# A change to a kernel

A Trainium2 kernel in Tile. Each change is traced through the code before it is run; then its result is given, and at the end why.

## The inputs

From the reference program:

~~~python
D_MODEL = 2048
BATCH = 1
SEQ = 256
DEPTH = 1
POOL_WIDTH = D_MODEL // 2
POOL_WINDOWS = (2, 4, 8, 16)
N_POOL_GROUPS = len(POOL_WINDOWS)
POOL_GROUP = POOL_WIDTH // N_POOL_GROUPS
N_Q_HEADS = 16
N_KV_HEADS = 4
GROUP = N_Q_HEADS // N_KV_HEADS
HEAD_DIM = D_MODEL // N_Q_HEADS
NSA_WIDTH = N_Q_HEADS * HEAD_DIM
KV_WIDTH = N_KV_HEADS * HEAD_DIM
CMP_BLOCK = 32
CMP_STRIDE = 16
CMP_HIDDEN = 2 * HEAD_DIM
SEL_BLOCK = 64
N_SEL = 16
WINDOW = 512
Q_BLOCK = 128
ROPE_THETA = 10000.0
EPS = 1e-6
NEG = -1e30
FORCE = 1e6
N_BRANCHES = 2
IN_SPLITS = (POOL_WIDTH, POOL_WIDTH, NSA_WIDTH, KV_WIDTH, KV_WIDTH, KV_WIDTH, KV_WIDTH,
             KV_WIDTH, KV_WIDTH, NSA_WIDTH, 3 * N_Q_HEADS)
D_IN = sum(IN_SPLITS)
kernel_name = "hybrid_pool_nsa_gated_block"
_drawn_inputs = setup_inputs
def setup_inputs(seed: int = 0) -> dict:
    key = jax.random.key(seed)
    ks = jax.random.split(key, 20)
    f32 = jnp.float32
    nrm = lambda k, shape, fan: jax.random.normal(k, shape, f32) * (fan ** -0.5)
    L = DEPTH
    return {
        "x": jax.random.normal(ks[0], (BATCH, SEQ, D_MODEL), f32),
        "norm_w": 1.0 + 0.05 * jax.random.normal(ks[1], (L, D_MODEL), f32),
        "w_in": nrm(ks[2], (L, D_MODEL, D_IN), D_MODEL),
        "pool_mix": nrm(ks[3], (L, N_POOL_GROUPS, POOL_GROUP, POOL_GROUP), POOL_GROUP),
        "pool_scale": 1.0 + 0.1 * jax.random.normal(ks[4], (L, POOL_WIDTH), f32),
        "cmp_pe_k": 0.1 * jax.random.normal(ks[5], (L, CMP_BLOCK, HEAD_DIM), f32),
        "cmp_w1_k": nrm(ks[6], (L, CMP_BLOCK, HEAD_DIM, CMP_HIDDEN), CMP_BLOCK * HEAD_DIM),
        "cmp_w2_k": nrm(ks[7], (L, CMP_HIDDEN, HEAD_DIM), CMP_HIDDEN),
        "cmp_pe_v": 0.1 * jax.random.normal(ks[8], (L, CMP_BLOCK, HEAD_DIM), f32),
        "cmp_w1_v": nrm(ks[9], (L, CMP_BLOCK, HEAD_DIM, CMP_HIDDEN), CMP_BLOCK * HEAD_DIM),
        "cmp_w2_v": nrm(ks[10], (L, CMP_HIDDEN, HEAD_DIM), CMP_HIDDEN),
        "w_pool_out": nrm(ks[11], (L, POOL_WIDTH, D_MODEL), POOL_WIDTH),
        "w_nsa_out": nrm(ks[12], (L, NSA_WIDTH, D_MODEL), NSA_WIDTH),
        "w_merge": nrm(ks[13], (L, D_MODEL, N_BRANCHES * D_MODEL), D_MODEL),
        "b_merge": 0.01 * jax.random.normal(ks[14], (L, N_BRANCHES * D_MODEL), f32),
        "w_out": nrm(ks[15], (L, D_MODEL, D_MODEL), D_MODEL),
        "final_norm_w": 1.0 + 0.05 * jax.random.normal(ks[16], (D_MODEL,), f32),
    }
def setup_inputs(seed=0):
    import zlib
    import numpy as np
    out = dict(_drawn_inputs(seed))
    spreads = {}
    factors = {'cmp_pe_k': 8.0,
     'cmp_w1_k': 3.357,
     'cmp_w2_k': 3.213,
     'cmp_pe_v': 7.552,
     'b_merge': 47.565}
    for name, (base, spread) in spreads.items():
        noise = np.random.default_rng([zlib.crc32(name.encode()), seed]).standard_normal(out[name].shape)
        drawn = base * np.exp(spread * noise) if base else spread * noise
        out[name] = __import__('jax').numpy.asarray(drawn.astype(out[name].dtype))
    for name, factor in factors.items():
        out[name] = (out[name] * factor).astype(out[name].dtype)
    return out
~~~

## The kernel

This version passes the check below.

~~~python
import math
from collections import deque
import numpy as np
import concourse.bass as bass
import concourse.bacc as bacc
import concourse.tile as tile
from concourse import mybir
from concourse.bass_utils import run_bass_kernel_spmd
F32 = mybir.dt.float32
F32R = mybir.dt.float32r
BF16 = mybir.dt.bfloat16
AF = mybir.ActivationFunctionType
OP = mybir.AluOpType
AX = mybir.AxisListType
PSUM = bass.MemoryType.PSUM
D = 2048
S = 256
KT = D // 128
PW = 1024
NQ, NKV, GRP, HD = 16, 4, 4, 128
KVW = NKV * HD
CB, CS, CH = 32, 16, 256
NCMP = (S - CB) // CS + 1
WINDOWS = (2, 4, 8, 16)
EPS = 1e-6
NEG = -1e30
SCALE = HD ** -0.5
NBR = 3 * NQ
U0 = 0
GP0 = U0 + PW
Q0 = GP0 + PW
KC0 = Q0 + D
VC0 = KC0 + KVW
KS0 = VC0 + KVW
VS0 = KS0 + KVW
KW0 = VS0 + KVW
VW0 = KW0 + KVW
GN0 = VW0 + KVW
GB0 = GN0 + D
PCOLS = list(range(U0, U0 + PW)) + list(range(GP0, GP0 + PW)) + list(range(GB0, GB0 + NBR))
PCH = [(0, 420), (420, 840), (840, 1260), (1260, 1680), (1680, 2096)]
CONST = {}
_off = 0
for _n, _w in (("ident", 128), ("m0", 272), ("m1", 272), ("cos", 128), ("sin", 256), ("inval", 1),
               ("pair", 2), ("ccos", 64), ("csin", 128), ("psc", 8), ("pek", 32), ("pev", 32),
               ("w2k", 256), ("w2v", 256)):
    CONST[_n] = (_off, _off + _w)
    _off += _w
NCONST = _off + (_off % 2)
NB = 1056
def tables():
    half = HD // 2
    inv = (10000.0 ** (-np.arange(half, dtype=np.float64) / half)).astype(np.float32)
    def rot(pos):
        ang = (pos.astype(np.float32)[:, None] * inv[None, :]).astype(np.float64)
        return np.cos(ang).astype(np.float32), np.sin(ang).astype(np.float32)
    t = {}
    t["ident"] = np.eye(128, dtype=np.float32)
    q = np.arange(128)
    causal = np.where(q[None, :] <= q[:, None], 0.0, NEG).astype(np.float32)
    n = np.arange(16)
    end = n * CS + CB - 1
    cm = [np.where((end[None, :] <= (i * 128 + q)[:, None]) & (n < NCMP)[None, :], 0.0, NEG).astype(np.float32)
          for i in range(2)]
    t["m0"] = np.concatenate([cm[0], causal, causal], 1)
    t["m1"] = np.concatenate([cm[1], np.zeros((128, 256), np.float32)], 1)
    c, s = rot(np.arange(S))
    t["cos"] = np.concatenate([c[:128], c[128:]], 1)
    t["sin"] = np.concatenate([-s[:128], s[:128], -s[128:], s[128:]], 1)
    t["inval"] = (q < CB - 1).astype(np.float32)[:, None]
    rows = np.arange(128)
    g = (rows % 32) // 16
    t["pair"] = np.stack([g == 0, g == 1], 1).astype(np.float32)
    c, s = rot(np.arange(NCMP) * CS + CB - 1)
    c, s = np.repeat(c, NKV, 0), np.repeat(s, NKV, 0)
    pad = np.zeros((128 - NCMP * NKV, half), np.float32)
    t["ccos"] = np.concatenate([c, pad], 0)
    t["csin"] = np.concatenate([np.concatenate([-s, s], 1), np.concatenate([pad, pad], 1)], 0)
    tt = np.arange(S)
    band = np.zeros((128, 4, 384), np.float32)
    icnt = np.zeros((4, S), np.float32)
    for gi, w in enumerate(WINDOWS):
        cnt = np.minimum(tt + 1, w).astype(np.float32)
        m = ((tt[:, None] <= tt[None, :]) & (tt[:, None] > tt[None, :] - w)).astype(np.float32)
        m -= np.diag(cnt)
        band[:, gi, :256] = m[:128]
        band[:, gi, 256:] = m[128:, 128:]
        icnt[gi] = 1.0 / cnt
    t["band"] = band.reshape(128, 1536)
    t["icnt"] = np.ascontiguousarray(np.broadcast_to(icnt.reshape(1, 1024), (128, 1024)))
    return t
class Unit:
    def __init__(self, n, mm=None, pre=None, post=None):
        self.n, self.mm, self.pre, self.post = n, mm, pre, post
        self.off = 0
def units_of(kind, i):
    if kind == "mix":
        return 2
    return 4 if kind == "po" else 8
def chunk(kind, i=0):
    return [(kind, i, j) for j in range(units_of(kind, i))]
def plan():
    seq = []
    for two in zip(chunk("p", 0), chunk("p", 1)):
        seq += two
    for c in (("p", 2), ("mix", 0), ("p", 3), ("p", 4), ("kc", 0), ("vc", 0)):
        seq += chunk(*c)
    for w, pair in (("w1k", ("ks", "kw")), ("w1v", ("vs", "vw"))):
        big = chunk(pair[0]) + chunk(pair[1])
        for j, u in enumerate(chunk(w)):
            seq += big[2 * j:2 * j + 2] + [u]
    for i in range(4):
        for kind in ("gn", "q", "m", "po"):
            seq += chunk(kind, i)
    for c in (("m", 4), ("m", 5), ("no", 0), ("no", 1), ("m", 6), ("no", 2), ("m", 7), ("no", 3)):
        seq += chunk(*c)
    for i in range(4):
        seq += chunk("wo", i)
    return seq
KVCOL = {"kc": KC0, "vc": VC0, "ks": KS0, "kw": KW0, "vs": VS0, "vw": VW0}
def columns(kind, i):
    if kind == "p":
        return PCOLS[PCH[i][0]:PCH[i][1]]
    if kind in KVCOL:
        return slice(KVCOL[kind], KVCOL[kind] + KVW)
    if kind == "q":
        return slice(Q0 + i * 512, Q0 + i * 512 + 512)
    if kind == "gn":
        return slice(GN0 + i * 512, GN0 + i * 512 + 512)
    return slice(i * 512, i * 512 + 512)
def width(kind, i):
    return PCH[i][1] - PCH[i][0] if kind == "p" else 512
SOURCE = {"m": "w_merge", "po": "w_pool_out", "no": "w_nsa_out", "wo": "w_out"}
def pack_weights(a):
    packed = {}
    for kind, i, j in plan():
        if j:
            continue
        if kind == "mix":
            m = a["pool_mix"].reshape(4, 2, 128, 256).transpose(2, 0, 1, 3).reshape(128, 2, 1024)
            w = m.transpose(1, 0, 2)
        elif kind in ("w1k", "w1v"):
            w = a["cmp_w1_k" if kind == "w1k" else "cmp_w1_v"].reshape(2, 8, 2, 128, CH).transpose(1, 3, 2, 0, 4)
        else:
            w = a[SOURCE.get(kind, "w_in")]
            w = w.reshape(w.shape[-2], w.shape[-1])[:, columns(kind, i)]
            w = w.reshape(w.shape[0] // 256, 2, 128, -1).transpose(0, 2, 1, 3)
        packed[kind, i] = np.ascontiguousarray(w).reshape(w.shape[0], -1)
    return np.concatenate([packed[kind, i][j] for kind, i, j in plan()])
def body(nc, tc, d, out):
    wts, xT, xn, cst, bic, nwt, bmr, fnw = (d[k] for k in ("wts", "xT", "xn", "cst", "bic", "nwt", "bmr", "fnw"))
    sb = tc.alloc_tile_pool(name="sb", bufs=1)
    cp = tc.alloc_tile_pool(name="cp", bufs=1)
    pp = tc.alloc_tile_pool(name="pp", bufs=1, space=PSUM)
    def blk(dt, name):
        return sb.tile([128, NB], dt, tag="B", bufs=NBLK, name=name)
    def half(dt, name):
        return sb.tile([128, 512], dt, tag="H", bufs=NHALF, name=name)
    def small(cols, name, bufs=4):
        return sb.tile([128, cols], F32, tag=f"s{cols}", bufs=bufs, name=name)
    def psum(tag, name):
        return pp.tile([128, 512], F32, tag=tag, bufs={"P": 4, "S": 2, "T": 2}[tag], name=name)
    mm, act, dve, pool = nc.tensor.matmul, nc.scalar.activation, nc.vector, nc.gpsimd
    def split(hi, lo, src, scale=None, eng=None):
        if scale is None:
            act(hi, src, AF.Copy)
            (eng or dve).tensor_tensor(lo, src, hi.bitcast(F32), op=OP.subtract)
        else:
            act(hi, src, AF.Copy, scale=scale)
            dve.scalar_tensor_tensor(lo, src, scale, hi.bitcast(F32), op0=OP.mult, op1=OP.subtract)
    def split4(parts, srcs):
        for (hi, lo), x in zip(parts, srcs):
            act(hi, x, AF.Copy)
        for (hi, lo), x in zip(parts, srcs):
            dve.tensor_tensor(lo, x, hi.bitcast(F32), op=OP.subtract)
    def mm3(o, ah, al, bh, bl, start, stop):
        mm(o, ah, bh, start=start, stop=False)
        mm(o, ah, bl, start=False, stop=False)
        mm(o, al, bh, start=False, stop=stop)
    nw = cp.tile([128, KT], F32, name="nw")
    ct = cp.tile([128, NCONST], F32, name="ct")
    def C(name):
        a, b = CONST[name]
        return ct[:, a:b]
    rstd = cp.tile([128, 2], F32, name="rstd")
    cosr = cp.tile([128, 2, 64], F32, name="cosr")
    sinr = cp.tile([128, 2, 2, 64], F32, name="sinr")
    gates = cp.tile([128, NQ, 2, 3], F32, name="gates")
    ss2 = cp.tile([128, 2, 5], F32, name="ss2")
    lanes = {k: deque() for k in "eacdb"}
    def later(lane, gen):
        lanes[lane].append(gen)
    def advance():
        for qd in lanes.values():
            if qd:
                try:
                    next(qd[0])
                except StopIteration:
                    qd.popleft()
    def rsqrt(r, v):
        t = small(2, "rt")[:, :v.shape[1]]
        act(r, v, AF.Sqrt)
        dve.reciprocal(r, r)
        dve.tensor_tensor(t, r, r, op=OP.mult)
        dve.tensor_tensor(t, t, v, op=OP.mult)
        dve.tensor_scalar(t, t, -0.5, 1.5, op0=OP.mult, op1=OP.add)
        return t
    xh, xl = [], []
    def x_piece(j):
        st = half(F32, f"xs{j}")
        if j == 0:
            nc.scalar.dma_start(nw, nwt)
            nc.scalar.dma_start(st[:, :256], xT[j][:, :256])
            unit_load(0, 0)
            nc.sync.dma_start(st[:, 256:], xT[j][:, 256:])
            unit_load(0, 1)
        else:
            nc.sync.dma_start(st, xT[j])
        if j % 2 == 0:
            xh.append(blk(F32R, f"xh{j}"))
            xl.append(blk(F32R, f"xl{j}"))
        return st
    def x_split(j, st, k):
        kt = 2 * j + k
        o = (kt % 4) * 256
        split(xh[kt // 4][:, o:o + 256], xl[kt // 4][:, o:o + 256], st[:, k * 256:k * 256 + 256],
              scale=nw[:, kt:kt + 1])
    def xs(kt, tok):
        o = (kt % 4) * 256 + tok * 128
        return xh[kt // 4][:, o:o + 128], xl[kt // 4][:, o:o + 128]
    sq = cp.tile([128, 512], F32, name="sq")
    ones = cp.tile([128, 2], F32, name="ones")
    def x_square(j, st):
        if j == 0:
            pool.memset(ones, 1.0)
            act(sq, st, AF.Square)
        else:
            act(st, st, AF.Square)
            pool.tensor_tensor(sq, sq, st, op=OP.add)
    def warm():
        z = half(BF16, "zero")
        dve.memset(z, 0.0)
        ps = psum("T", "warm")
        for _ in range(NWARM):
            mm(ps, z[:, :128], z, start=True, stop=True)
    def norms():
        yield
        ps = psum("T", "nrm")
        for tok in range(2):
            for k in range(2):
                o = k * 256 + tok * 128
                mm(ps[:, tok * 2:tok * 2 + 2], sq[:, o:o + 128], ones, start=k == 0, stop=k == 1)
        v = small(2, "rv")
        dve.tensor_scalar(v, ps[:, :4].rearrange("p (t c) -> p t c", t=2)[:, :, 0], 1.0 / D, EPS,
                          op0=OP.mult, op1=OP.add)
        yield
        t = rsqrt(rstd, v)
        dve.tensor_tensor(rstd, rstd, t, op=OP.mult)
        yield
    def rope_tables():
        for tok in range(2):
            r = rstd[:, tok:tok + 1]
            dve.tensor_scalar(cosr[:, tok], C("cos")[:, tok * 64:tok * 64 + 64], r, None, op0=OP.mult)
            dve.tensor_scalar(sinr[:, tok].rearrange("p a b -> p (a b)"),
                              C("sin")[:, tok * 128:tok * 128 + 128], r, None, op0=OP.mult)
        yield
    uh = [None, None]
    ul = [None, None]
    gpn = [None, None]
    mixw = []
    gpT = []
    yph, ypl = [], []
    def evac_p(i, ps):
        c0, c1 = PCH[i]
        for tok in range(2):
            r = rstd[:, tok:tok + 1]
            a, b = c0, min(c1, PW)
            if a < b:
                if uh[tok] is None:
                    uh[tok], ul[tok] = blk(F32R, f"uh{tok}"), blk(F32R, f"ul{tok}")
                split(uh[tok][:, a:b], ul[tok][:, a:b], ps[tok][:, :b - a], scale=r)
                if b < c1:
                    yield
            a, b = max(c0, PW), min(c1, 2 * PW)
            if a < b:
                if gpn[tok] is None:
                    gpn[tok] = blk(F32, f"gpn{tok}")
                act(gpn[tok][:, a - PW:b - PW], ps[tok][:, a - c0:b - c0], AF.Silu, scale=r)
            a, b = 2 * PW, c1
            if a < b:
                act(gates[:, :, tok, :], ps[tok][:, a - c0:b - c0].rearrange("p (h b) -> p h b", b=3),
                    AF.Sigmoid, scale=r)
            if tok == 0:
                yield
        if i == 2:
            later("a", pool_sums())
        if i == 4:
            later("a", pool_mix())
    plh, pll = [], []
    bt = []
    def pool_load():
        bt.extend(blk(F32, f"bt{k}") for k in range(3))
        for k, w in enumerate((1024, 512, 1024)):
            nc.sync.dma_start(bt[k][:, :w], bic[k][:, :w])
    def pool_bands():
        r1 = blk(F32R, "r1")
        r2 = blk(F32R, "r2")
        act(r1[:, :1024], bt[0][:, :1024], AF.Copy)
        act(r2[:, :512], bt[1][:, :512], AF.Copy)
        bt[:2] = [r1, r2]
        yield
    def pool_sums():
        r1, r2, ic = bt
        bt.clear()
        yield
        t = None
        for j in range(9):
            if j:
                split(plh[-1][:, o], pll[-1][:, o], t, eng=pool)
            if j == 8:
                break
            g = j // 2
            ps = psum("T", f"pp{j}")[:, :256]
            c = slice(j * 128, j * 128 + 128)
            mm(ps, uh[0][:, c], r1[:, g * 256:g * 256 + 256], start=True, stop=False)
            mm(ps, ul[0][:, c], r1[:, g * 256:g * 256 + 256], start=False, stop=False)
            mm(ps[:, 128:], uh[1][:, c], r2[:, g * 128:g * 128 + 128], start=False, stop=False)
            mm(ps[:, 128:], ul[1][:, c], r2[:, g * 128:g * 128 + 128], start=False, stop=True)
            t = half(F32, f"pt{j}")[:, :256]
            dve.tensor_tensor(t, ps, ic[:, g * 256:g * 256 + 256], op=OP.mult)
            if j % 4 == 0:
                plh.append(blk(F32R, f"plh{j}"))
                pll.append(blk(F32R, f"pll{j}"))
            o = slice((j % 4) * 256, (j % 4) * 256 + 256)
            yield
    def pool_mix():
        yield
        for j in range(8):
            ps = psum("T", f"gt{j}")
            for tok in range(2):
                nc.tensor.transpose(ps[:, tok * 128:tok * 128 + 128], gpn[tok][:, j * 128:j * 128 + 128], C("ident"))
            if j % 4 == 0:
                gpT.append(blk(F32, f"gpT{j}"))
            act(gpT[-1][:, (j % 4) * 256:(j % 4) * 256 + 256], ps[:, :256], AF.Copy, scale=C("psc")[:, j:j + 1])
            if j % 2:
                yield
        t = None
        for j in range(9):
            if j:
                split(yph[-1][:, o], ypl[-1][:, o], t, eng=pool)
            if j == 8:
                break
            g, dt = divmod(j, 2)
            ps = psum("T", f"mz{j}")[:, :256]
            for c2 in range(2):
                k = g * 2 + c2
                wh, wl = mixw[k // 4]
                o = (k % 4) * 256 + dt * 128
                ah, al = wh[:, o:o + 128], wl[:, o:o + 128]
                o = (k % 4) * 256
                mm3(ps, ah, al, plh[k // 4][:, o:o + 256], pll[k // 4][:, o:o + 256], c2 == 0, c2 == 1)
            t = half(F32, f"yt{j}")[:, :256]
            o = slice((j % 4) * 256, (j % 4) * 256 + 256)
            dve.tensor_tensor(t, ps, gpT[j // 4][:, o], op=OP.mult)
            if j % 4 == 0:
                yph.append(blk(F32R, f"yph{j}"))
                ypl.append(blk(F32R, f"ypl{j}"))
            yield
    KTt = [blk(F32R, f"KT{h}") for h in range(NKV)]
    Vt = {}
    cst_ = {}
    vstk = cp.tile([96, NKV, 128], F32R, name="vstk")
    def kth(h, a, b):
        return KTt[h][:, a:b], KTt[h][:, 528 + a:528 + b]
    def rope(ps, tok, name):
        a, b = half(F32, name + "a"), half(F32, name + "b")
        v = ps.rearrange("p (h e c) -> p h e c", h=4, e=2)
        bv = b.rearrange("p (h e c) -> p h e c", h=4, e=2)
        cb = cosr[:, tok][:, None, :].to_broadcast([128, 8, 64])
        dve.tensor_tensor(a.rearrange("p (h c) -> p h c", c=64), ps.rearrange("p (h c) -> p h c", c=64), cb, op=OP.mult)
        for e in range(2):
            sbv = sinr[:, tok, e][:, None, :].to_broadcast([128, 4, 64])
            dve.tensor_tensor(bv[:, :, e], v[:, :, 1 - e], sbv, op=OP.mult)
        pool.tensor_tensor(a, a, b, op=OP.add)
        return a
    def evac_ck(kind, ps):
        nat = []
        for tok in range(2):
            t = half(F32, f"{kind}n{tok}")
            act(t, ps[tok], AF.Copy, scale=rstd[:, tok:tok + 1])
            nat.append(t)
            if tok == 0:
                yield
        later("c", comp_in(kind, nat))
    def comp_in(kind, nat):
        A = [blk(F32, f"{kind}A{i}") for i in range(2)]
        st = [blk(F32R, f"{kind}S{i}") for i in range(4)]
        cst_[kind] = st
        pe = C("pek" if kind == "kc" else "pev")
        for tok in range(2):
            ps = psum("T", f"{kind}t{tok}")
            for h in range(4):
                nc.tensor.transpose(ps[:, h * 128:h * 128 + 128], nat[tok][:, h * 128:h * 128 + 128], C("ident"))
            yield
            pv = ps.rearrange("p (h j r) -> p h j r", h=4, r=16)
            for w in range(2):
                j0, j1 = (0, 8 - tok) if w == 0 else (1 - tok, 8)
                n0 = tok * 8 + j0 - w
                o = A[w][:, :960].rearrange("p (r n h) -> p h n r", r=16, h=4)
                for h in range(4):
                    dve.tensor_tensor(o[:, h, n0:n0 + j1 - j0, :], pv[:, h, j0:j1, :],
                                      pe[:, w * 16:w * 16 + 16][:, None, :].to_broadcast([128, j1 - j0, 16]), op=OP.add)
            yield
        for w in range(2):
            for hf in range(2):
                s = st[w * 2 + hf][:, :960].rearrange("p (r m) -> p r m", m=120)
                a = A[w][:, hf * 480:hf * 480 + 480].rearrange("p (r m) -> p r m", m=60)
                split(s[:, :, :60], s[:, :, 60:], a, eng=pool)
            yield
    def mm_w1(kind, j, ps, hl):
        wh, wl = hl
        st = cst_["kc" if kind == "w1k" else "vc"]
        for k in range(2):
            r = 2 * j + k
            for w in range(2):
                s = st[w * 2 + r // 8][:, (r % 8) * 120:(r % 8) * 120 + 120]
                o = k * 512 + w * 256
                mm(ps[:120, :256], s, wh[:, o:o + 256], start=(r == 0 and w == 0), stop=False)
                mm(ps[:120, :256], s, wl[:, o:o + 256], start=False, stop=(r == 15 and w == 1))
    def comp_out(kind, ps):
        sfx = kind[-1]
        t = half(F32, f"c{sfx}o")
        act(t[:120, :256], ps[:120, :256], AF.Copy)
        yield
        yield
        pt = psum("T", f"c{sfx}t")
        for f in range(2):
            nc.tensor.transpose(pt[:, f * 120:f * 120 + 120], t[:120, f * 128:f * 128 + 128], C("ident")[:120, :120])
        pv = pt[:, :240].rearrange("p (f a m) -> p f a m", f=2, a=2)
        t1 = half(F32, f"c{sfx}1")
        h1 = t1[:, :120].rearrange("p (f m) -> p f m", f=2)
        act(h1, pv[:, :, 0], AF.Copy)
        dve.tensor_tensor(h1, pv[:, :, 1], h1, op=OP.add)
        yield
        w2 = C("w2" + sfx)
        if sfx == "k":
            act(h1, h1, AF.Silu)
            yield
            yield
            po = psum("T", "cko")
            for f in range(2):
                mm(po[:60, :128], h1[:, f], w2[:, f * 128:f * 128 + 128], start=f == 0, stop=f == 1)
            kr = half(F32, "ckr")
            x = po[:60, :128]
            cb = C("ccos")[:60, None, :].to_broadcast([60, 2, 64])
            dve.tensor_tensor(kr[:60, :128].rearrange("p (e c) -> p e c", e=2), x.rearrange("p (e c) -> p e c", e=2), cb,
                              op=OP.mult)
            for e in range(2):
                dve.tensor_tensor(kr[:60, 128 + e * 64:192 + e * 64], x[:, 64 - e * 64:128 - e * 64],
                                  C("csin")[:60, e * 64:e * 64 + 64], op=OP.mult)
            dve.tensor_tensor(kr[:60, :128], kr[:60, :128], kr[:60, 128:256], op=OP.add)
            yield
            yield
            pt = psum("T", "ckT")
            nc.tensor.transpose(pt[:, :60], kr[:60, :128], C("ident")[:60, :60])
            pv = pt[:, :60].rearrange("p (n h) -> p h n", h=4)
            split4([kth(h, 0, 15) for h in range(4)], [pv[:, h] for h in range(4)])
            for h in range(4):
                hi, lo = kth(h, 15, 16)
                dve.memset(hi.bitcast(F32), 0.0)
                dve.memset(lo.bitcast(F32), 0.0)
            yield
        else:
            hv = half(F32, "cvh")
            hs = blk(F32, "cvs")
            hvv = hv[:, :120].rearrange("p (f n h) -> p f n h", f=2, h=4)
            act(hv[:, :120].rearrange("p (f m) -> p f m", f=2), h1, AF.Silu)
            hsv = hs[:, :768].rearrange("p (f h c n) -> p f h c n", f=2, h=4, n=16)
            dve.memset(hs[:, :768], 0.0)
            for f in range(2):
                for h in range(4):
                    dve.tensor_copy(hsv[:, f, h, :, :15], hvv[:, f, :, h][:, None, :].to_broadcast([128, 6, 15]))
            yield
            yield
            po = psum("T", "cvo")
            for h in range(4):
                for f in range(2):
                    mm(po[:96, h * 128:h * 128 + 128], hs[:, f * 384 + h * 96:f * 384 + h * 96 + 96],
                       w2[:, f * 128:f * 128 + 128], start=f == 0, stop=f == 1)
            vf = vstk.rearrange("p h e -> p (h e)")
            act(vf, po[:96], AF.Copy)
            dve.tensor_tensor(vf[32:64], po[32:64], vf[32:64].bitcast(F32), op=OP.subtract)
            yield
    def evac_k(kind, ps):
        b = 0 if kind == "ks" else 1
        rot = []
        for tok in range(2):
            rot.append(rope(ps[tok], tok, f"{kind}r{tok}"))
            if tok == 0:
                yield
        later("a", keys(kind, b, rot))
    def keys(kind, b, rot):
        yield
        for tok in range(2):
            pt = psum("T", f"{kind}T{tok}")
            for h in range(4):
                nc.tensor.transpose(pt[:, h * 128:h * 128 + 128], rot[tok][:, h * 128:h * 128 + 128], C("ident"))
            a = 16 + tok * 256 + b * 128
            split4([kth(h, a, a + 128) for h in range(4)], [pt[:, h * 128:h * 128 + 128] for h in range(4)])
            if tok == 0:
                yield
    def evac_v(kind, ps):
        b = 0 if kind == "vs" else 1
        for tok in range(2):
            t = Vt[tok, b] = blk(F32R, f"V{tok}{b}")
            split(t[:, :512], t[:, 512:1024], ps[tok], scale=rstd[:, tok:tok + 1])
            if tok == 0:
                yield
    qTt, gnT = {}, {}
    def evac_q(i, ps):
        rot = []
        for tok in range(2):
            rot.append(rope(ps[tok], tok, f"q{i}r{tok}"))
            if tok == 0:
                yield
        later("a", queries(i, rot))
    def queries(i, rot):
        yield
        qTt[i] = (blk(F32R, f"qh{i}"), blk(F32R, f"ql{i}"))
        for tok in range(2):
            pt = psum("T", f"qT{i}{tok}")
            for h in range(4):
                nc.tensor.transpose(pt[:, h * 128:h * 128 + 128], rot[tok][:, h * 128:h * 128 + 128], C("ident"))
            hi, lo = (x[:, :1024].rearrange("p (h t) -> p h t", h=4)[:, :, tok * 128:tok * 128 + 128] for x in qTt[i])
            split(hi, lo, pt.rearrange("p (h t) -> p h t", h=4))
            if tok == 0:
                yield
        for pr in range(2):
            later("b", attend(i, pr))
    def evac_gn(i, ps):
        nat = []
        for tok in range(2):
            t = half(F32, f"gn{i}{tok}")
            act(t, ps[tok], AF.Silu, scale=rstd[:, tok:tok + 1])
            nat.append(t)
        yield
        later("a", gate_t(i, nat))
    def gate_t(i, nat):
        yield
        gnT[i] = blk(F32, f"gnT{i}")
        for tok in range(2):
            pt = psum("T", f"gT{i}{tok}")
            for h in range(4):
                nc.tensor.transpose(pt[:, h * 128:h * 128 + 128], nat[tok][:, h * 128:h * 128 + 128], C("ident"))
            act(gnT[i][:, :1024].rearrange("p (h t) -> p h t", h=4)[:, :, tok * 128:tok * 128 + 128],
                pt.rearrange("p (h t) -> p h t", h=4), AF.Copy)
            yield
    yTt = {}
    def attend(hk, pr):
        nm = f"{hk}{pr}"
        Cn = small(192, f"Cn{nm}", bufs=2)
        Cv = Cn.rearrange("p (i c g n) -> p i c g n", i=2, c=3, g=2)
        P1h, P1l, P0 = blk(F32R, f"P1h{nm}"), blk(F32R, f"P1l{nm}"), blk(F32R, f"P0{nm}")
        v1h, v1l = (x[:, :1024].rearrange("p (k g q) -> p k g q", k=4, g=2) for x in (P1h, P1l))
        v0h, v0l = (P0[:, a:a + 512].rearrange("p (k g q) -> p k g q", k=2, g=2) for a in (0, 512))
        qh, ql = qTt[hk]
        Ss, cfs = {}, {}
        SC = ((0, 0, 272, 0, C("m0")), (1, 0, 272, 272, C("m1")), (1, 272, 528, 544, C("m0")[:, 16:]))
        def scores(g, js):
            hd = pr * 2 + g
            if g not in Ss:
                Ss[g] = blk(F32, f"S{nm}{g}")
            Sg = Ss[g]
            for j in js:
                tok, a, b, o, m = SC[j]
                ps = psum("S", f"S{nm}{g}{j}")[:, :b - a]
                qo = hd * 256 + tok * 128
                kh, kl = kth(hk, a, b)
                mm3(ps, qh[:, qo:qo + 128], ql[:, qo:qo + 128], kh, kl, True, True)
                dve.tensor_tensor(Sg[:, o:o + b - a], ps, m, op=OP.add)
        def probs(g):
            Sg = Ss[g]
            mx = small(6, f"mx{nm}{g}")
            sm = small(6, f"sm{nm}{g}")
            dve.tensor_reduce(mx[:, 1:3], Sg[:, 16:272].rearrange("p (b k) -> p b k", b=2), axis=AX.X, op=OP.max)
            t1 = Sg[:, 288:800].rearrange("p (k b c) -> p b k c", k=2, b=2)
            dve.tensor_reduce(mx[:, 4:6], t1, axis=AX.XY, op=OP.max)
            cc = Sg[:, :544].rearrange("p (i c) -> p i c", i=2)[:, :, :16]
            dve.tensor_reduce(mx.rearrange("p (i b) -> p i b", i=2)[:, :, 0], cc, axis=AX.X, op=OP.max)
            dve.tensor_scalar(mx, mx, -1e29, -SCALE, op0=OP.max, op1=OP.mult)
            cfs[g] = mx, sm
        def expo(g):
            Sg = Ss[g]
            mx, sm = cfs[g]
            for i in range(2):
                for b in range(3):
                    k = i * 3 + b
                    s = part(Sg, i, b)
                    act(s, s, AF.Exp, bias=mx[:, k:k + 1], scale=SCALE, accum_out=sm[:, k:k + 1])
        def part(Sg, i, b):
            if b == 0:
                return Sg[:, i * 272:i * 272 + 16]
            if i == 0:
                return Sg[:, b * 128 - 112:b * 128 + 16]
            return Sg[:, 288:800].rearrange("p (k b c) -> p b k c", k=2, b=2)[:, b - 1]
        def weigh(g):
            Sg, sm = Ss[g], cfs[g][1]
            dve.tensor_tensor(sm[:, 0:1], sm[:, 0:1], C("inval"), op=OP.add)
            dve.reciprocal(sm, sm)
            dve.tensor_tensor(sm, sm, gates[:, hk * 4 + pr * 2 + g].rearrange("p i b -> p (i b)"), op=OP.mult)
            for i in range(2):
                dve.tensor_scalar(Cv[:, i, :, g], part(Sg, i, 0)[:, None, :].to_broadcast([128, 3, 16]),
                                  sm[:, i * 3:i * 3 + 1], None, op0=OP.mult)
                for b in range(1, 3):
                    s = part(Sg, i, b)
                    dve.tensor_scalar(s, s, sm[:, i * 3 + b:i * 3 + b + 1], None, op0=OP.mult)
        def turn1(g):
            Sg = Ss[g]
            p1 = psum("T", f"p1{nm}{g}")
            for k in range(4):
                nc.tensor.transpose(p1[:, k * 128:k * 128 + 128], Sg[:, 288 + k * 128:416 + k * 128], C("ident"))
            split(v1h[:, :, g], v1l[:, :, g], p1.rearrange("p (k q) -> p k q", k=4))
        def turn0(g):
            Sg = Ss[g]
            p0 = psum("T", f"p0{nm}{g}")
            for k in range(2):
                nc.tensor.transpose(p0[:, k * 128:k * 128 + 128], Sg[:, 16 + k * 128:144 + k * 128], C("ident"))
            split(v0h[:, :, g], v0l[:, :, g], p0[:, :256].rearrange("p (k q) -> p k q", k=2))
        if pr == 0:
            yield
            yield
        scores(0, (0, 1))
        yield
        scores(0, (2,))
        probs(0)
        yield
        expo(0)
        yield
        scores(1, (0, 1))
        yield
        scores(1, (2,))
        probs(1)
        yield
        weigh(0)
        expo(1)
        yield
        yield
        turn1(0)
        yield
        turn0(0)
        weigh(1)
        yield
        yield
        turn1(1)
        yield
        turn0(1)
        yield
        pc = psum("T", f"pc{nm}")
        for i in range(2):
            nc.tensor.transpose(pc[:96, i * 128:i * 128 + 128], Cn[:, i * 96:i * 96 + 96], C("ident"))
        Pc = half(F32R, f"Pc{nm}")
        Pv = Pc[:96].rearrange("p (i g q) -> p i g q", i=2, g=2)
        pcv = pc[:96, :256].rearrange("p (i q) -> p i q", i=2)
        for g in range(2):
            act(Pv[:, :, g], pcv, AF.Copy, scale=C("pair")[:96, g:g + 1])
            dve.scalar_tensor_tensor(Pv[64:96, :, g], pcv[64:96], C("pair")[64:96, g:g + 1],
                                     Pv[64:96, :, g].bitcast(F32), op0=OP.mult, op1=OP.subtract)
        later("d", values(hk, pr, Pv, v0h, v0l, v1h, v1l))
    def values(hk, pr, Pv, v0h, v0l, v1h, v1l):
        nm = f"{hk}{pr}"
        yield
        yield
        po = psum("T", f"po{nm}")
        pov = po.rearrange("p (g t) -> p g t", g=2)
        hs = slice(hk * 128, hk * 128 + 128)
        hs2 = slice(512 + hk * 128, 640 + hk * 128)
        for i in range(2):
            o = pov[:, :, i * 128:i * 128 + 128]
            mm(o, vstk[:, hk], Pv[:, i], start=True, stop=False)
            n = 2 * (i + 1)
            vh, vl = (v0h, v0l) if i == 0 else (v1h, v1l)
            for k in range(n):
                V = Vt[k // 2, k % 2]
                mm3(o, V[:, hs], V[:, hs2], vh[:, k], vl[:, k], False, k == n - 1)
        yield
        if pr == 0:
            yTt[hk] = (blk(F32R, f"yh{hk}"), blk(F32R, f"yl{hk}"))
        t = half(F32, f"y{nm}")
        cs = slice(pr * 512, pr * 512 + 512)
        dve.tensor_tensor(t, po, gnT[hk][:, cs], op=OP.mult)
        yield
        split(yTt[hk][0][:, cs], yTt[hk][1][:, cs], t, eng=pool)
    gm = {}
    merged = {}
    mh, ml = [], []
    bbt = {}
    def load_bias(i):
        bbt[i] = half(F32, f"bb{i}")
        nc.sync.dma_start(bbt[i], bmr[:, i * 512:i * 512 + 512].to_broadcast([128, 512]))
    def evac_m(i, ps):
        bb = bbt.pop(i)
        gm[i] = blk(F32, f"gm{i}")
        for tok in range(2):
            t = gm[i][:, tok * 512:tok * 512 + 512]
            dve.scalar_tensor_tensor(t, ps[tok], rstd[:, tok:tok + 1], bb, op0=OP.mult, op1=OP.add)
            yield
        t = gm[i][:, :1024]
        act(t, t, AF.Sigmoid)
    def evac_po(i, ps):
        g = gm.pop(i)
        for tok in range(2):
            if i % 2 == 0:
                merged[tok, i // 2] = blk(F32, f"mg{tok}{i}")
            dve.tensor_tensor(merged[tok, i // 2][:, (i % 2) * 512:(i % 2) * 512 + 512], ps[tok],
                              g[:, tok * 512:tok * 512 + 512], op=OP.mult)
            if tok == 0:
                yield
    def evac_no(i, ps):
        g = gm.pop(4 + i)
        for tok in range(2):
            t = g[:, tok * 512:tok * 512 + 512]
            m = merged[tok, i // 2][:, (i % 2) * 512:(i % 2) * 512 + 512]
            dve.tensor_tensor(t, ps[tok], t, op=OP.mult)
            pool.tensor_tensor(m, m, t, op=OP.add)
            if tok == 0:
                yield
        later("a", merge_t(i))
    def merge_t(i):
        yield
        mh.append(blk(F32R, f"mh{i}"))
        ml.append(blk(F32R, f"ml{i}"))
        for tok in range(2):
            m = merged[tok, i // 2]
            pt = psum("T", f"mT{i}{tok}")
            for h in range(4):
                o = (i % 2) * 512 + h * 128
                nc.tensor.transpose(pt[:, h * 128:h * 128 + 128], m[:, o:o + 128], C("ident"))
            hi, lo = (x[i][:, :1024].rearrange("p (h t) -> p h t", h=4)[:, :, tok * 128:tok * 128 + 128] for x in (mh, ml))
            split(hi, lo, pt.rearrange("p (h t) -> p h t", h=4))
            if tok == 0:
                yield
    fn = []
    ot = {}
    xrt = {}
    vs_ = {}
    def load_res(i):
        if not fn:
            act(small(1, "warm"), rstd[:, :1], AF.Sqrt)
            for k in range(2):
                f = blk(F32, f"fn{k}")
                nc.sync.dma_start(f[:, :1024], fnw[:, k * 1024:k * 1024 + 1024].to_broadcast([128, 1024]))
                fn.append(f)
        xrt[i] = blk(F32, f"xr{i}")
        nc.sync.dma_start(xrt[i][:, :1024].rearrange("p (t c) -> p t c", t=2),
                          xn.rearrange("(t p) c -> p t c", p=128)[:, :, i * 512:i * 512 + 512])
    def residual(i, tok, ps, a, b, eng):
        if (tok, i // 2) not in ot:
            ot[tok, i // 2] = blk(F32, f"ot{tok}{i}")
        c = slice((i % 2) * 512 + a, (i % 2) * 512 + b)
        o = ot[tok, i // 2][:, c]
        xr = xrt[i][:, tok * 512 + a:tok * 512 + b]
        k = 4 if a else i
        dve.tensor_tensor(xr, ps, xr, op=OP.add)
        def rest():
            act(ps, xr, AF.Square, accum_out=ss2[:, tok, k:k + 1])
            eng.tensor_tensor(o, xr, fn[i // 2][:, c], op=OP.mult)
        return rest
    def evac_wo(i, ps):
        rest = [residual(i, tok, ps[tok], 0, 512, pool) for tok in range(2)]
        for f in rest:
            yield
            f()
    def begin(tok, n):
        v = vs_[tok] = small(1, f"fv{tok}")
        dve.tensor_reduce(v, ss2[:, tok, :n], axis=AX.X, op=OP.add)
        dve.tensor_scalar(v, v, 1.0 / D, EPS, op0=OP.mult, op1=OP.add)
    def finish(tok, n):
        v, r = vs_[tok], small(1, f"fr{tok}")
        dve.tensor_scalar(v, ss2[:, tok, n:n + 1], 1.0 / D, v, op0=OP.mult, op1=OP.add)
        act(r, v, AF.Sqrt)
        t = small(1, f"ft{tok}")
        dve.reciprocal(r, r)
        dve.scalar_tensor_tensor(t, r, v, r, op0=OP.mult, op1=OP.mult)
        dve.tensor_scalar(t, t, -0.5, 1.5, op0=OP.mult, op1=OP.add)
        for k in range(4):
            o = ot[tok, k // 2][:, k % 2 * 512:k % 2 * 512 + 512]
            dve.tensor_scalar(o, o, r, t, op0=OP.mult, op1=OP.mult)
            nc.sync.dma_start(out[tok * 128:tok * 128 + 128, k * 512:k * 512 + 512], o)
    def act_of(kind, kt, tok):
        if kind == "po":
            h, l, k = yph[kt // 4], ypl[kt // 4], kt % 4
        elif kind == "no":
            (h, l), k = yTt[kt // 4], kt % 4
        elif kind == "wo":
            h, l, k = mh[kt // 4], ml[kt // 4], kt % 4
        else:
            return xs(kt, tok)
        o = k * 256 + tok * 128
        return h[:, o:o + 128], l[:, o:o + 128]
    def chunk_units(kind, i):
        w = width(kind, i)
        nk = 8 if kind == "po" else 16
        last = kind == "wo" and i == 3
        ps = {}
        held = []
        def mm_tok(j, hl, k, tok, a=0, b=w):
            wh, wl = hl
            if (tok, a) not in ps:
                ps[tok, a] = psum("S" if (kind, i) == ("p", 1) else "P", f"{kind}{i}{tok}{a}")
            kt = 2 * j + k
            ah, al = act_of(kind, kt, tok)
            mm3(ps[tok, a][:, :b - a], ah, al, wh[:, k * w + a:k * w + b], wl[:, k * w + a:k * w + b],
                kt == 0, kt == nk - 1)
        def mk(j):
            def f(hl):
                for k in range(2):
                    for tok in range(1 if last else 2):
                        mm_tok(j, hl, k, tok)
                if last:
                    held.append((j, hl))
            return f
        evac = {"p": evac_p, "q": evac_q, "gn": evac_gn, "m": evac_m, "po": evac_po, "no": evac_no, "wo": evac_wo}
        def post():
            if last:
                begin(0, 3)
                residual(3, 0, ps[0, 0], 0, 512, dve)()
                finish(0, 3)
                for a in (0, 256):
                    for j, hl in held:
                        for k in range(2):
                            mm_tok(j, hl, k, 1, a, a + 256)
                    residual(3, 1, ps[1, a][:, :256], a, a + 256, dve)()
                    if a == 0:
                        begin(1, 4)
                finish(1, 4)
                return
            p = [ps[t, 0][:, :w] for t in range(2)]
            if kind in evac:
                later("e", evac[kind](i, p))
            else:
                later("e", (evac_ck if kind in ("kc", "vc") else evac_k if kind in ("ks", "kw") else evac_v)(kind, p))
        pre = {"m": load_bias, "wo": load_res}.get(kind)
        n = units_of(kind, i)
        return [Unit(2 * w, mk(j), pre if j == 2 else None, post if j == n - 1 else None) for j in range(n)]
    def w1_units(kind):
        box = []
        def mk(j):
            def f(hl):
                if not box:
                    box.append(psum("S", kind))
                mm_w1(kind, j, box[0], hl)
            return f
        def post():
            later("c", comp_out(kind, box[0]))
        return [Unit(1024, mk(j), None, post if j == 7 else None) for j in range(8)]
    made = {}
    units = []
    for kind, i, j in plan():
        if (kind, i) not in made:
            if kind == "mix":
                made[kind, i] = [Unit(1024, mixw.append) for _ in range(2)]
            elif kind in ("w1k", "w1v"):
                made[kind, i] = w1_units(kind)
            else:
                made[kind, i] = chunk_units(kind, i)
        units.append(made[kind, i][j])
        units[-1].i = i
    off = 0
    for u in units:
        u.off = off
        off += 128 * u.n
    N = len(units)
    raw, hl, xst, xsq = {}, {}, {}, []
    def unit_load(s, k=None):
        u = units[s]
        if s not in raw:
            raw[s] = blk(F32, f"w{s}")
        c = slice(0, u.n) if k is None else slice(k * u.n // 2, (k + 1) * u.n // 2)
        nc.sync.dma_start(raw[s][:, c], wts[u.off:u.off + 128 * u.n].rearrange("(p n) -> p n", p=128)[:, c])
    def load(s):
        if s >= N:
            return
        if s < 16 and s % 2 == 0:
            xst[s] = x_piece(s // 2)
        if s:
            unit_load(s)
        if s == 24:
            nc.sync.dma_start(ct, cst)
        if s == 18:
            pool_load()
        if units[s].pre:
            units[s].pre(units[s].i)
    def cut(s):
        if s >= N:
            return
        u = units[s]
        h, l = blk(F32R, f"h{s}"), blk(F32R, f"l{s}")
        r = raw.pop(s)
        n = u.n // 2
        st = xst.pop(s, None)
        if s == 0:
            for k in range(2):
                o = slice(k * n, k * n + n)
                dve.tensor_copy(h[:, o], r[:, o])
                x_split(0, st, k)
                dve.tensor_tensor(l[:, o], r[:, o], h[:, o].bitcast(F32), op=OP.subtract)
        else:
            if st is not None:
                for k in range(2):
                    x_split(s // 2, st, k)
            split(h[:, :u.n], l[:, :u.n], r[:, :u.n])
        if s % 2 and s < 16:
            x_square(s // 2, xsq.pop())
        if st is not None:
            xsq.append(st)
        hl[s] = (h, l)
    warm()
    loaded = cutted = 0
    for s in range(N):
        more = min(max(0, (s - (N - 28)) // 3), 5)
        while loaded <= min(s + AHEAD + more, N - 1):
            load(loaded)
            loaded += 1
        while cutted <= min(s + CUT + more, N - 1):
            cut(cutted)
            cutted += 1
        u = units[s]
        u.mm(hl.pop(s))
        if s == 14:
            later("e", norms())
        if s == 34:
            later("c", rope_tables())
        if s == 20:
            later("a", pool_bands())
        if u.post:
            u.post()
        advance()
    assert not any(lanes.values()), "work left over"
    for p in (pp, cp, sb):
        p.release()
NBLK = 46
NHALF = 8
NWARM = 8
AHEAD = 6
CUT = 3
def build():
    nc = bacc.Bacc("TRN2", target_bir_lowering=False, num_devices=1, dynamic_dma_scratch_size=1024)
    return nc
def kernel(**inputs):
    a = {k: np.asarray(v) for k, v in inputs.items()}
    t = tables()
    x = a["x"].reshape(S, D)
    arrays = {}
    arrays["wts"] = pack_weights(a)
    arrays["xT"] = np.ascontiguousarray(x.T.reshape(8, 2, 128, S).transpose(0, 2, 1, 3)).reshape(8, 128, 512)
    arrays["xn"] = np.ascontiguousarray(x)
    t["psc"] = np.ascontiguousarray(a["pool_scale"].reshape(8, 128).T)
    t["pek"] = np.ascontiguousarray(a["cmp_pe_k"].reshape(CB, HD).T)
    t["pev"] = np.ascontiguousarray(a["cmp_pe_v"].reshape(CB, HD).T)
    t["w2k"] = np.ascontiguousarray(a["cmp_w2_k"].reshape(2, 128, HD).transpose(1, 0, 2)).reshape(128, 256)
    t["w2v"] = np.ascontiguousarray(a["cmp_w2_v"].reshape(2, 128, HD).transpose(1, 0, 2)).reshape(128, 256)
    cst = np.zeros((128, NCONST), np.float32)
    for k, (lo, hi) in CONST.items():
        cst[:, lo:hi] = t[k]
    arrays["cst"] = cst
    band = t["band"].reshape(128, 4, 384)
    bic = np.zeros((3, 128, 1024), np.float32)
    bic[0] = band[:, :, :256].reshape(128, 1024)
    bic[1, :, :512] = band[:, :, 256:].reshape(128, 512)
    bic[2] = t["icnt"]
    arrays["bic"] = bic
    arrays["nwt"] = np.ascontiguousarray(a["norm_w"].reshape(KT, 128).T)
    arrays["bmr"] = np.ascontiguousarray(a["b_merge"].reshape(1, 2 * D))
    arrays["fnw"] = np.ascontiguousarray(a["final_norm_w"].reshape(1, D))
    nc = build()
    d = {k: nc.dram_tensor(k, v.shape, F32, kind="ExternalInput").ap() for k, v in arrays.items()}
    out = nc.dram_tensor("out", (S, D), F32, kind="ExternalOutput").ap()
    with tile.TileContext(nc) as tc:
        with tc.manual_schedule():
            body(nc, tc, d, out)
    r = run_bass_kernel_spmd(nc, [arrays], core_ids=[0])
    return r.results[0]["out"].reshape(1, S, D)
~~~

## The check

Each version is built for the chip and then run in the instruction-level simulator with its race detector on. The run must end, and the outputs must be finite and agree with the reference within bounds. A version can fail by a data race, a semaphore race, a deadlock, NaN or inf, wrong values, a read of memory that it has not written, or a refusal by the build. The simulator fills memory that was never written with NaN and refuses most reads of bytes that still belong to an earlier tile. Tile gives a tile its slot at its first write; tiles of one tag take their slots in the order in which the code first writes them, while other ready work may be reordered; a deadlock over slots is found when the kernel is built.

## Change 1, to the kernel above

~~~diff
--- before.py
+++ after.py
@@ -110,11 +110,16 @@
         for j, u in enumerate(chunk(w)):
             seq += big[2 * j:2 * j + 2] + [u]
     for i in range(4):
-        for kind in ("gn", "q", "m", "po"):
+        for kind in ("q", "gn", "m", "po"):
             seq += chunk(kind, i)
     for c in (("m", 4), ("m", 5), ("no", 0), ("no", 1), ("m", 6), ("no", 2), ("m", 7), ("no", 3)):
         seq += chunk(*c)
-    for i in range(4):
+    a, b = chunk("wo", 0), chunk("wo", 1)
+    seq += a[:2]
+    for j in range(6):
+        seq += [b[j], a[j + 2]]
+    seq += b[6:]
+    for i in range(2, 4):
         seq += chunk("wo", i)
     return seq
 KVCOL = {"kc": KC0, "vc": VC0, "ks": KS0, "kw": KW0, "vs": VS0, "vw": VW0}
@@ -205,6 +210,19 @@
         dve.tensor_tensor(t, t, v, op=OP.mult)
         dve.tensor_scalar(t, t, -0.5, 1.5, op0=OP.mult, op1=OP.add)
         return t
+    def turn(name, srcs, dst):
+        r = blk(F32, name + "R")
+        for tok, src in enumerate(srcs):
+            dve.transpose(r[:, tok * 512:tok * 512 + 512].rearrange("p (b h j) -> p h b j", b=4, h=4),
+                          src.rearrange("p (h b j) -> p h b j", h=4, b=4))
+        yield
+        rv = r[:, :1024].rearrange("p (k b x) -> p k b x", k=2, b=4)
+        dv = dst[:, :1024].rearrange("p (k a x) -> p k a x", k=2, a=4)
+        for a in range(4):
+            for b in range(4):
+                nc.sync.dma_start(dv[32 * b:32 * b + 32, :, a], rv[32 * a:32 * a + 32, :, b])
+    def by_head(g):
+        return g[:, :1024].rearrange("p (c h j) -> p h c j", h=4, j=32)
     xh, xl = [], []
     def x_piece(j):
         st = half(F32, f"xs{j}")
@@ -335,15 +353,12 @@
             yield
     def pool_mix():
         yield
-        for j in range(8):
-            ps = psum("T", f"gt{j}")
-            for tok in range(2):
-                nc.tensor.transpose(ps[:, tok * 128:tok * 128 + 128], gpn[tok][:, j * 128:j * 128 + 128], C("ident"))
-            if j % 4 == 0:
-                gpT.append(blk(F32, f"gpT{j}"))
-            act(gpT[-1][:, (j % 4) * 256:(j % 4) * 256 + 256], ps[:, :256], AF.Copy, scale=C("psc")[:, j:j + 1])
-            if j % 2:
-                yield
+        for k in range(2):
+            gpT.append(blk(F32, f"gpT{k}"))
+            yield from turn(f"gp{k}", [gpn[tok][:, k * 512:k * 512 + 512] for tok in range(2)], gpT[k])
+            yield
+        for _ in range(TURN - 1):
+            yield
         t = None
         for j in range(9):
             if j:
@@ -361,7 +376,8 @@
                 mm3(ps, ah, al, plh[k // 4][:, o:o + 256], pll[k // 4][:, o:o + 256], c2 == 0, c2 == 1)
             t = half(F32, f"yt{j}")[:, :256]
             o = slice((j % 4) * 256, (j % 4) * 256 + 256)
-            dve.tensor_tensor(t, ps, gpT[j // 4][:, o], op=OP.mult)
+            dve.scalar_tensor_tensor(t.rearrange("p (c x) -> p c x", c=8), ps.rearrange("p (c x) -> p c x", c=8),
+                                     C("psc")[:, j:j + 1], by_head(gpT[j // 4])[:, j % 4], op0=OP.mult, op1=OP.mult)
             if j % 4 == 0:
                 yph.append(blk(F32R, f"yph{j}"))
                 ypl.append(blk(F32R, f"ypl{j}"))
@@ -501,14 +517,15 @@
         later("a", keys(kind, b, rot))
     def keys(kind, b, rot):
         yield
-        for tok in range(2):
-            pt = psum("T", f"{kind}T{tok}")
-            for h in range(4):
-                nc.tensor.transpose(pt[:, h * 128:h * 128 + 128], rot[tok][:, h * 128:h * 128 + 128], C("ident"))
-            a = 16 + tok * 256 + b * 128
-            split4([kth(h, a, a + 128) for h in range(4)], [pt[:, h * 128:h * 128 + 128] for h in range(4)])
-            if tok == 0:
-                yield
+        g = blk(F32, f"{kind}T")
+        yield from turn(kind, rot, g)
+        for _ in range(TURN):
+            yield
+        runs = [[KTt[h][:, z + 16 + b * 128:z + 400 + b * 128] for z in (0, 528)] for h in range(4)]
+        split4([[runs_of(t) for t in pair] for pair in runs],
+               [by_head(g)[:, h].rearrange("p (k a) j -> p k a j", k=2) for h in range(4)])
+    def runs_of(t):
+        return t.rearrange("p (k a j) -> p k a j", a=4, j=32)[:, ::2]
     def evac_v(kind, ps):
         b = 0 if kind == "vs" else 1
         for tok in range(2):
@@ -527,14 +544,11 @@
     def queries(i, rot):
         yield
         qTt[i] = (blk(F32R, f"qh{i}"), blk(F32R, f"ql{i}"))
-        for tok in range(2):
-            pt = psum("T", f"qT{i}{tok}")
-            for h in range(4):
-                nc.tensor.transpose(pt[:, h * 128:h * 128 + 128], rot[tok][:, h * 128:h * 128 + 128], C("ident"))
-            hi, lo = (x[:, :1024].rearrange("p (h t) -> p h t", h=4)[:, :, tok * 128:tok * 128 + 128] for x in qTt[i])
-            split(hi, lo, pt.rearrange("p (h t) -> p h t", h=4))
-            if tok == 0:
-                yield
+        g = blk(F32, f"qT{i}")
+        yield from turn(f"q{i}", rot, g)
+        for _ in range(TURN):
+            yield
+        split(*(x[:, :1024].rearrange("p (h c j) -> p h c j", h=4, j=32) for x in qTt[i]), by_head(g))
         for pr in range(2):
             later("b", attend(i, pr))
     def evac_gn(i, ps):
@@ -548,13 +562,7 @@
     def gate_t(i, nat):
         yield
         gnT[i] = blk(F32, f"gnT{i}")
-        for tok in range(2):
-            pt = psum("T", f"gT{i}{tok}")
-            for h in range(4):
-                nc.tensor.transpose(pt[:, h * 128:h * 128 + 128], nat[tok][:, h * 128:h * 128 + 128], C("ident"))
-            act(gnT[i][:, :1024].rearrange("p (h t) -> p h t", h=4)[:, :, tok * 128:tok * 128 + 128],
-                pt.rearrange("p (h t) -> p h t", h=4), AF.Copy)
-            yield
+        yield from turn(f"gn{i}", nat, gnT[i])
     yTt = {}
     def attend(hk, pr):
         nm = f"{hk}{pr}"
@@ -687,7 +695,8 @@
             yTt[hk] = (blk(F32R, f"yh{hk}"), blk(F32R, f"yl{hk}"))
         t = half(F32, f"y{nm}")
         cs = slice(pr * 512, pr * 512 + 512)
-        dve.tensor_tensor(t, po, gnT[hk][:, cs], op=OP.mult)
+        dve.tensor_tensor(t.rearrange("p (g c j) -> p g c j", g=2, j=32), po.rearrange("p (g c j) -> p g c j", g=2, j=32),
+                          by_head(gnT[hk])[:, pr * 2:pr * 2 + 2], op=OP.mult)
         yield
         split(yTt[hk][0][:, cs], yTt[hk][1][:, cs], t, eng=pool)
     gm = {}
@@ -729,16 +738,12 @@
         yield
         mh.append(blk(F32R, f"mh{i}"))
         ml.append(blk(F32R, f"ml{i}"))
-        for tok in range(2):
-            m = merged[tok, i // 2]
-            pt = psum("T", f"mT{i}{tok}")
-            for h in range(4):
-                o = (i % 2) * 512 + h * 128
-                nc.tensor.transpose(pt[:, h * 128:h * 128 + 128], m[:, o:o + 128], C("ident"))
-            hi, lo = (x[i][:, :1024].rearrange("p (h t) -> p h t", h=4)[:, :, tok * 128:tok * 128 + 128] for x in (mh, ml))
-            split(hi, lo, pt.rearrange("p (h t) -> p h t", h=4))
-            if tok == 0:
-                yield
+        g = blk(F32, f"mT{i}")
+        o = (i % 2) * 512
+        yield from turn(f"m{i}", [merged[tok, i // 2][:, o:o + 512] for tok in range(2)], g)
+        for _ in range(TURN):
+            yield
+        split(*(x[i][:, :1024].rearrange("p (h c j) -> p h c j", h=4, j=32) for x in (mh, ml)), by_head(g))
     fn = []
     ot = {}
     xrt = {}
@@ -942,6 +947,7 @@
 NHALF = 8
 NWARM = 8
 AHEAD = 6
+TURN = 4
 CUT = 3
 def build():
     nc = bacc.Bacc("TRN2", target_bir_lowering=False, num_devices=1, dynamic_dma_scratch_size=1024)
~~~

### Trace

1. The hunks in order.
- `plan()`: `q` now comes before `gn`, and `wo` 0 and 1 interleave.
- New `turn` (tag-B tile R, `dve.transpose`, 16 sync DMAs) and `by_head`.
- `pool_mix`: the PE turns go, and `psc` moves into the `yt` multiply.
- `keys`, `queries`, `gate_t`, `merge_t` use `turn`. Tile `g` joins tag B, and fewer T banks are used.
- `values` reads `gnT` by head.
- `TURN = 4` is new.

2. Does `turn` produce the transpose? R is written as `p (b h j) -> p h b j`. Each 32x32 block gives R[32a+i, k, b, h, j] = src_k[32a+j, h*128+32b+i]. The DMA `dv[32 * b:32 * b + 32, :, a]` from `rv[32 * a:32 * a + 32, :, b]` moves it to dst[32b+i, k, a, h, j]. The partition is then the feature within the head, and c = 4k+a gives token 32c+j. `by_head` reads `(c h j) -> h c j`, so tokens come in order 0..255. The 16 DMAs cover 4 partition blocks x 4 values of a x 2 x 128, which is all 1024 columns. Each steps partitions in dim 0 only. No byte stays unwritten.

3. Are the operands legal? Source and R are F32 in SBUF, all 128 partitions, blocks of 32. The Trainium skill gives the DVE transpose as 32x32 blocks from SBUF to SBUF. The patterns have at most three free dims. The `yt` multiply has one PSUM input, `ps`. `psc` is a [128, 1] F32 SBUF scalar starting at partition 0, as `gpT` does, so the quadrants agree.

4. `keys`, b = 1: the slice is z+144 to z+528, 384 columns, k = 3. `[:, ::2]` leaves k = 0 and 2, columns 144..271 and 400..527. The old `a = 16 + tok * 256 + b * 128` gives 144 and 400. For z = 528 the end is 1056 = NB. `runs_of` is bound before any generator runs.

5. `psc`: `C("psc")[:, j:j + 1]` with `by_head(gpT[j // 4])[:, j % 4]` is feature j*128+p. The old code scaled the same features. `ct` loads at unit 24, and the first use of its `psc` columns is at step 50.

6. Unit numbers: p 0..23, mix 24..25, p3/p4 to 41, kc to 49, vc to 57, w1k group to 81, w1v group to 105. Then 28 units per i. q0 is 106..113, q3 190..197, gn3 198..205, m3 206..213, po3 214..217, m4/m5 to 233, no0 234..241, wo0/1 282..297, N = 314.

7. Does lane a fall behind? `pool_mix` starts at 42; turns 43 to 46, waits to 49, multiplies 50..57, ends 58. `keys` ks runs 69..75 and kw 81..87. `queries(0)` runs 114..120. No backlog exists, and `attend(0,0)` starts at 120. An `attend` pair takes 15 + 13 = 28 calls, exactly one period.

8. Is `yTt[3]` written before `no` 0 reads it? `attend(3,0)` runs 204..218 and `attend(3,1)` 219..231. `values(3,1)` runs 232..236 and splits at 236. The read of kt 14 is at 241. The margin is 5 units, because `q` moved 8 earlier.

9. Is `gnT[i]` written before it is read? For i = 0, gn ends at 121, `gate_t` transposes at 123 and issues its DMAs at 124. `values(0,0)` multiplies at 138. The written order closes it, and Tile supplies the DMA wait. `vstk` comes from a `comp_out` started at 105, well before 137.

10. `mh[3]`: no3 ends at 281, and `merge_t(3)` runs 282..288. Unit a[6] of `wo` 0, the first to need kt 12, is 293. Appends stay in order 0..3.

11. PSUM tag P, 4 banks. wo0 takes two at 282 while no3 holds two. no3's evacuation is written at 281 and 282, before b[0] at 284. wo2 at 298 needs wo0's pair, last touched at 297 by `rest`. wo3 at 306 needs wo1's pair, finished at 300. No bank wait points forward.

12. `pack_weights` and unit offsets both follow `plan()`, and j = 0 of every chunk still precedes its others. `xr` for wo1 is loaded at its own j = 2.

13. Tag B, 46 slots. Weights hold 9 after `mm(s)`, and 12 at the peak of `cut`. At advance 204: x 8, KT 4, V 4, yph/ypl 4, merged 4, yT 6, gnT 1, P 3, g 1, q 2 = 37. With 9 this is 46 and fits. At 199 and 200, with R and g, the others also reach at most 37.

14. Advance 213: x 8, KT 4, V 4, yph/ypl 4, yT 6, merged 4, q 2, gnT 1, S 2, gm 1, P1 2 = 38, plus 9 = 47. Is this a deadlock? The excess P1l waits on ACT/DVE. PE can still run `mm(214)`: h/l 214 were cut at 211, and its P banks were freed by gn3. That frees two, giving 45.

15. `load(220)` then makes 46, and h217 must wait. PE goes on with `turn0(0)`, whose S0 was weighed at 211 and which uses the other T bank, then `mm(215)`. That frees h/l 215 and the first yph/ypl pair. No PE instruction there needs h217. At 216 the others are 36 plus 10 = 46 after `mm(216)`. The earlier kernel reaches 48 at `cut(218)` by the same count, released by `mm(215)`, so such waits resolve across engines.

16. The sync queue now carries the turn DMAs behind weight loads. At 200, `load(206)` needs 36 + 10 = 46 slots, so it does not wait for R to be freed by the DMAs behind it. In window 213..217 no turn is pending.

17. Other spaces. Tag H shrinks in lifetime: `rot` is released by the DVE transposes. In the `wo` phase B holds mh/ml 8, fn 2, xr up to 3, ot 4 and about 22 weights, under 46. The keys and pool phases stay under 42.

18. Weighing: layouts, order of writes and bank waits all close. The riskiest new access is P1 at advance 213 with 47 tag-B tiles, closed by `mm(214)` and `mm(215)` needing nothing behind it. What remains open is the builder's handling of the multi-dim `dve.transpose`, which no printed line decides. The forecast is a pass.

Verdict before the run: it passes the check (chance of passing: 77 in 100).

### Result

The version passed the check. It also gave the right result on a Trainium2 chip.

## Why change 1 passed

A near version read memory that it had not written, or went out of bounds:

~~~text
RuntimeError: Attempt to read data for sbuf tensor mh3_7283 (id: 1169) accessed memory that's potentially conflicting with
  - h281_7171 (line 156, 
~~~

From that version to this one:

~~~diff
--- before.py
+++ after.py
@@ -115,5 +115,10 @@
     for c in (("m", 4), ("m", 5), ("no", 0), ("no", 1), ("m", 6), ("no", 2), ("m", 7), ("no", 3)):
         seq += chunk(*c)
-    for i in range(4):
+    a, b = chunk("wo", 0), chunk("wo", 1)
+    seq += a[:2]
+    for j in range(6):
+        seq += [b[j], a[j + 2]]
+    seq += b[6:]
+    for i in range(2, 4):
         seq += chunk("wo", i)
     return seq
~~~

The ordering that decides it is `mh[3]` against `wo`. `no` 3 ends at unit 281 and `evac_no` finishes in advance 282, where `merge_t(3)` takes its first `yield`. It transposes at 283 and issues the DMAs at 284. `for _ in range(TURN):` then holds it over 284 to 287, so its `split` first writes `mh3` in advance 288.

`u.mm(hl.pop(s))` comes before `advance()`. With plain `seq += chunk("wo", i)`, `wo` 0 holds units 282 to 289, and j = 6, the first to need kt 12, is 288. That matmul is written before the split, so `mh3` has no slot yet. The near version's message reports exactly this: a read of `mh3` that conflicts with `h281`. Only the `plan()` lines differ.

Here `seq += [b[j], a[j + 2]]` puts a[6] at 293 and b[6] at 296. Both come after the split, and Tile then supplies the waits. The check states the rule that a slot comes with the first write, and the generators in the code fix the written order. In the kernel before the change, `merge_t(3)` wrote `mh3` at 283 and 284, which protected plain order.

The trace in hindsight. Step 10 decided it: `merge_t(3)` runs 282 to 288 and the first need is unit 293. Recounted, both hold. Step 18 ranked P1 at advance 213 as the riskiest access, while the near version shows `mh3` to be the dependency that a small change of order breaks. The pass settles the open doubt over the multi-dimensional `dve.transpose`, and that the 47-tile count of step 14 is no deadlock. In step 17, "under 42" and "about 22 weights" rested on no written count.

To carry over. When a change adds waiting steps to a generator that fills a matmul operand, count the advance of its first write against the first unit that reads it, remembering that the unit's matmuls are written before that step's advance.
